# A change to a kernel

A Trainium2 kernel in Tile. Each change is traced through the code before it is run; then its result is given, and at the end why.

## The inputs

From the reference program:

~~~python
D_MODEL = 1024
BATCH = 1
SEQ = 1024
DEPTH = 2
DEC_BATCH = 8
DEC_SEQ = 4
PAST_LEN = 2048
PAGE_SIZE = 128
HEAD_DIM = 64
N_Q_HEADS = 8
N_KV_HEADS = 2
Q_PER_KV = N_Q_HEADS // N_KV_HEADS
ATTN_WIDTH = N_Q_HEADS * HEAD_DIM
KV_WIDTH = N_KV_HEADS * HEAD_DIM
WINDOW = 128
ROPE_THETA = 10000.0
ATTN_SCALE = HEAD_DIM ** -0.5
SSM_HEAD_DIM = 64
N_SSM_HEADS = 16
SSM_WIDTH = N_SSM_HEADS * SSM_HEAD_DIM
N_SSM_GROUPS = 2
HEADS_PER_GROUP = N_SSM_HEADS // N_SSM_GROUPS
D_STATE = 128
CONV_W = 4
CONV_DIM = SSM_WIDTH + 2 * N_SSM_GROUPS * D_STATE
SSD_CHUNK = 128
MIX_WIDTH = ATTN_WIDTH + SSM_WIDTH
SPLITS = [ATTN_WIDTH,
          ATTN_WIDTH + KV_WIDTH,
          ATTN_WIDTH + 2 * KV_WIDTH,
          ATTN_WIDTH + 2 * KV_WIDTH + SSM_WIDTH,
          ATTN_WIDTH + 2 * KV_WIDTH + SSM_WIDTH + CONV_DIM]
IN_PROJ_WIDTH = ATTN_WIDTH + 2 * KV_WIDTH + SSM_WIDTH + CONV_DIM + N_SSM_HEADS
D_FF = -(-8 * D_MODEL // (3 * 256)) * 256
EPS = 1e-6
def setup_inputs(seed: int = 0) -> dict:
    key = jax.random.key(seed)
    ks = jax.random.split(key, 24)
    f32 = jnp.float32
    def nrm(k, shape, scale):
        return jax.random.normal(k, shape, f32) * scale
    n_win = min(WINDOW, PAST_LEN)
    dt0 = jnp.exp(jax.random.uniform(ks[10], (DEPTH, N_SSM_HEADS), f32)
                  * (math.log(0.1) - math.log(0.001)) + math.log(0.001))
    return {
        'x_prompt': nrm(ks[0], (BATCH, SEQ, D_MODEL), 1.0),
        'x_sample': nrm(ks[1], (DEC_BATCH, DEC_SEQ, D_MODEL), 1.0),
        'cache_win_k': nrm(ks[2], (DEPTH, DEC_BATCH, n_win, N_KV_HEADS, HEAD_DIM), 1.0),
        'cache_win_v': nrm(ks[3], (DEPTH, DEC_BATCH, n_win, N_KV_HEADS, HEAD_DIM), 1.0),
        'state_conv': nrm(ks[4], (DEPTH, DEC_BATCH, CONV_W - 1, CONV_DIM), 1.0),
        'state_ssm': nrm(ks[5], (DEPTH, DEC_BATCH, N_SSM_HEADS, SSM_HEAD_DIM, D_STATE), 0.5),
        'norm_mix': 1.0 + nrm(ks[6], (DEPTH, D_MODEL), 0.02),
        'w_in': nrm(ks[7], (DEPTH, D_MODEL, IN_PROJ_WIDTH), D_MODEL ** -0.5),
        'q_norm': 1.0 + nrm(ks[8], (DEPTH, HEAD_DIM), 0.02),
        'k_norm': 1.0 + nrm(ks[9], (DEPTH, HEAD_DIM), 0.02),
        'sinks': nrm(ks[11], (DEPTH, N_Q_HEADS), 0.5),
        'conv_w': nrm(ks[12], (DEPTH, CONV_W, CONV_DIM), CONV_W ** -0.5),
        'conv_b': nrm(ks[13], (DEPTH, CONV_DIM), 0.01),
        'dt_bias': dt0 + jnp.log(-jnp.expm1(-dt0)),
        'a_log': jnp.log(jax.random.uniform(ks[14], (DEPTH, N_SSM_HEADS), f32, 1.0, 16.0)),
        'd_skip': 1.0 + nrm(ks[15], (DEPTH, N_SSM_HEADS), 0.1),
        'ssm_norm': 1.0 + nrm(ks[16], (DEPTH, SSM_WIDTH), 0.02),
        'w_out': nrm(ks[17], (DEPTH, MIX_WIDTH, D_MODEL), MIX_WIDTH ** -0.5),
        'norm_ffn': 1.0 + nrm(ks[18], (DEPTH, D_MODEL), 0.02),
        'w_gate_up': nrm(ks[19], (DEPTH, D_MODEL, 2 * D_FF), D_MODEL ** -0.5),
        'w_down': nrm(ks[20], (DEPTH, D_FF, D_MODEL), D_FF ** -0.5),
    }
def setup_inputs(seed=0):
    import zlib
    import numpy as np
    out = dict(_drawn_inputs(seed))
    spreads = {}
    factors = {'q_norm': 21.354, 'sinks': 42.914, 'conv_b': 2.899, 'ssm_norm': 2.88, 'norm_ffn': 3.295}
    for name, (base, spread) in spreads.items():
        noise = np.random.default_rng([zlib.crc32(name.encode()), seed]).standard_normal(out[name].shape)
        drawn = base * np.exp(spread * noise) if base else spread * noise
        out[name] = __import__('jax').numpy.asarray(drawn.astype(out[name].dtype))
    for name, factor in factors.items():
        out[name] = (out[name] * factor).astype(out[name].dtype)
    return out
~~~

## The kernel

This version passes the check below. Parts that the changes do not touch are left out, as marked.

~~~python
from collections import deque
from contextlib import ExitStack
import numpy as np
import concourse.bass as bass
import concourse.tile as tile
from concourse import mybir
from concourse._compat import with_exitstack
F32 = mybir.dt.float32
F32R = mybir.dt.float32r
I32 = mybir.dt.int32
AF = mybir.ActivationFunctionType
ALU = mybir.AluOpType
AX = mybir.AxisListType
P = 128
L = 2
D = 1024
S = 1024
NB = 8
NS = 32
T = S + NS
TW = 352
NT = 3
# ... lines 23 to 29 left out
IN_ORDER = "d x10 x8 x0 x1 x2 x3 z0 x11 z1 x9 x4 z2 x5 z3 x6 z4 x7 z5 v z6 z7 k q0 q1 q2 q3".split()
# ... lines 31 to 35 left out
def _shape_constants():
    c = {}
    k = np.arange(P)
    c["ident"] = np.eye(P)
# ... lines 40 to 61 left out
    pos = np.concatenate([np.arange(S), np.tile(PAST + np.arange(4), NB)]).astype(np.float32)
# ... lines 63 to 68 left out
class Flow:
# ... lines 70 to 73 left out
    def push(self, name, gen, after=0, needs=()):
        self.open.add(name)
        self.queue.append([name, gen, self.now + after, needs])
    def later(self, f, after=1):
        self.soon.append([after, f])
    def push_slow(self, name, gen, pace=2):
        self.pace = pace
        self.open.add(name)
# ... lines 82 to 102 left out
    def tick(self, n=1):
# ... lines 104 to 114 left out
        if self.slow and self.anchor:
            with self.tc.issue_after(self.anchor.ins):
# ... lines 117 to 124 left out
def tsl(t):
    return slice(t * TW, (t + 1) * TW)
def psl(t):
    return slice(t * TW, min((t + 1) * TW, S))
@with_exitstack
def body(ctx: ExitStack, tc, A, outs):
    nc = tc.nc
    (y_p, y_s, o_wkp, o_wvp, o_convp, o_ssmp, o_wks, o_wvs, o_convs, o_ssms) = outs
    V, SC, G, TE, SY = nc.vector, nc.scalar, nc.gpsimd, nc.tensor, nc.sync
    sb = ctx.enter_context(tc.tile_pool(name="sb", bufs=1))
    ps = ctx.enter_context(tc.tile_pool(name="ps", bufs=1, space=bass.MemoryType.PSUM))
    dr = ctx.enter_context(tc.tile_pool(name="dr", bufs=1, space=bass.MemoryType.DRAM))
    count = [0]
    def mk(tag, shape, dtype=F32, bufs=1):
        count[0] += 1
        return sb.tile(shape, dtype, tag=tag, name=f"{tag}_{count[0]}", bufs=bufs)
    def slot(tag, shape, dtype=F32):
        return mk(tag, shape, dtype, 2 if tag[0] == "F" else 1)
# ... lines 143 to 147 left out
    def pbank():
        return bank("p", 5)
# ... lines 150 to 152 left out
    SY.dma_start(out=cst[:, 0:P], in_=A["const"][:, 0:P])
    gmr = slot("F1", [16, P])
    SC.dma_start(out=gmr, in_=A["norm_mix"].rearrange("l (k p) -> (l k) p", p=P))
# ... lines 156 to 158 left out
    ident, tri, blk, ones = C("ident"), C("tri"), C("blk"), C("ones")
    x = bigs()
    xr = []
    def load_x(b):
        r = slot(("A0", "A1", "A2", "A3", "A4", "A5", "F3", "F3", "F2")[b], [P, D])
        if b < 8:
            SY.dma_start(out=r, in_=A["x_prompt"][0, b * P:(b + 1) * P, :])
        else:
            SY.dma_start(out=r[0:NS], in_=A["x_sample"].rearrange("b t d -> (b t) d"))
        xr.append(r)
    for b in range(3):
        load_x(b)
    s9 = sb.tile([P, 9], F32, name="s9")
    V.memset(s9, 0.0)
    SC.activation(s9, s9, AF.Square)
    vc = sb.tile([P, 176], F32, name="vc")
    pt = pbank()
    TE.transpose(pt[:, 0:16], gmr, ident[0:16, 0:16])
# ... lines 177 to 188 left out
    def split(hi, lo, src, eng=None):
        SC.copy(hi, src)
        if eng is None:
            flip[0] += 1
            eng = V if flip[0] % 2 else G
        eng.tensor_tensor(lo, src, hi.bitcast(F32), op=ALU.subtract)
    wlist, wready, load = deque(), {}, [None]
    def load_next():
# ... lines 197 to 199 left out
        if cw == 16:
            both = mk("whi", [P, nk, 32], F32R, bufs=3)
            SC.copy(both[:, :, 0:16], raw)
            G.tensor_tensor(both[:, :, 16:32], raw, both[:, :, 0:16].bitcast(F32), op=ALU.subtract)
            wready[k] = both, None
            return
        hi = mk("whi", [P, nk, cw], F32R, bufs=3)
        lo = mk("w", [P, nk, cw], F32R, bufs=WB)
        SC.copy(hi, raw)
        G.tensor_tensor(lo, raw, hi.bitcast(F32), op=ALU.subtract)
        wready[k] = hi, lo
# ... lines 211 to 214 left out
    def w_cols(w, l, r0, nk, c0, cw):
        src = w[l, r0:r0 + nk * P, c0:c0 + cw].rearrange("(k p) m -> p k m", p=P)
        return lambda raw: SY.dma_start(out=raw, in_=src)
    def mm3(out, w, c0, cw, xs, nk, start=True, stop=True):
        hi, lo = w
        c = slice(c0, c0 + cw)
        if lo is None:
            for k in range(nk):
                for low in ((0, 1) if k < nk - 1 else (1, 0)):
                    n = 16 if low else 32
                    TE.matmul(out[0:n], lhsT=hi[:, k, 0:n], rhs=xs(k)[low], start=(k == 0 and not low), stop=(k == nk - 1 and not low))
            return
        for k in range(nk):
            xh, xl = xs(k)
            TE.matmul(out, lhsT=hi[:, k, c], rhs=xh, start=(start and k == 0), stop=False)
            TE.matmul(out, lhsT=hi[:, k, c], rhs=xl, start=False, stop=False)
            TE.matmul(out, lhsT=lo[:, k, c], rhs=xh, start=False, stop=(stop and k == nk - 1))
    def act_tiles():
        return ([mk("ahi", [P, KD, TW], F32R, 3) for _ in range(NT)],
                [mk("alo", [P, KD, TW], F32R, 3) for _ in range(NT)])
    def rsqrt(tag, src, n, bufs=2, scale=1.0, room=None):
        p, w = src.shape
        v, y, a = (room[0:p, i] for i in range(3)) if room is not None else (mk(tag + c, [P, w], bufs=bufs)[0:p] for c in "vya")
        V.tensor_scalar(v, src, 1.0 / n, EPS, op0=ALU.mult, op1=ALU.add)
        V.tensor_scalar(y.bitcast(I32), v.bitcast(I32), 1, None, op0=ALU.arith_shift_right)
        V.tensor_scalar(y.bitcast(I32), y.bitcast(I32), -1, 0x5f3759df, op0=ALU.mult, op1=ALU.add)
        for i in range(3):
            V.tensor_tensor(a, y, y, op=ALU.mult)
            V.scalar_tensor_tensor(a, a, -0.5, v, op0=ALU.mult, op1=ALU.mult)
            V.scalar_tensor_tensor(y, a, 1.5, y, op0=ALU.add, op1=ALU.mult)
        if scale != 1.0:
            V.tensor_scalar(y, y, scale, None, op0=ALU.mult)
        return y
    def rstd_of(sq, n):
        w = sq.shape[-1]
        q = w // 4
        pt = pbank()
        for c in range(4):
            TE.matmul(pt[0:q, 16 * c:16 * c + 1], lhsT=sq[:, c * q:(c + 1) * q], rhs=ones[:, 0:1], start=True, stop=True)
        return rsqrt("r4", pt[0:q, 0:64:16], n)
    def on_all(y):
        q = y.shape[0]
        pt = pbank()
        for c in range(4):
            TE.transpose(pt[:, c * q:(c + 1) * q], y[:, c:c + 1].to_broadcast([q, P]), ident[0:q, 0:q])
        return pt[:, 0:4 * q]
    def on_heads(y):
        q = TW // 4
        pt = pbank()
        for a in range(2):
            ye = mk("R", [q, 4, 64], bufs=3)
            V.tensor_copy(ye, y[:, 4 * a:4 * a + 4].unsqueeze(2).to_broadcast([q, 4, 64]))
            for c in range(2):
                TE.transpose(pt[:, (2 * a + c) * q:(2 * a + c + 1) * q], ye[:, 2 * c:2 * c + 2, :].rearrange("p h d -> p (h d)"), ident[0:q, 0:q])
        return pt[:, 0:TW]
    def norm_sq(k, src, acc):
        if k == 0:
            SC.activation(acc, src, AF.Square)
        else:
            sq = mk("nsq", [P, TW], bufs=2)
            SC.activation(sq, src, AF.Square)
            V.tensor_tensor(acc, acc, sq, op=ALU.add)
    def norm_end(x, gcol, u, t, root):
        r = on_all(root)
        for k in range(KD):
            s = mk("nu", [P, TW], bufs=3)
            V.scalar_tensor_tensor(s, x[k][:, tsl(t)], gcol(k), r, op0=ALU.mult, op1=ALU.mult)
            split(u[0][t][:, k, :], u[1][t][:, k, :], s, G if k % 4 else V)
    def accs():
        return [mk("R", [P, 380], bufs=3)[:, 0:TW] for _ in range(NT)]
# ... lines 285 to 288 left out
    def accumulate(x, name, nk, xs, norm=None, after=None):
        def one(m, t, w, c0):
            pt = gbank()
            mm3(pt[:, 0:TW], w, c0, P, xs(t), nk)
            d = x[m][:, tsl(t)]
            flow.anchor = V.tensor_tensor(d, pt[:, 0:TW], d, op=ALU.add)
# ... lines 295 to 298 left out
        for m in range(4 if late else 8):
            w = weights(name + (m,))
            for t in range(NT):
# ... lines 302 to 304 left out
        if late:
            ws = [weights(name + (m,)) for m in (4, 6)]
            for t in range(NT):
                for m in range(4, 8):
                    one(m, t, ws[m // 2 - 2], m % 2 * P)
                if norm:
                    gcol, u, acc = norm
                    def root(t=t):
                        y = rstd_of(acc[t], D)
                        flow.later(lambda: norm_end(x, gcol, u, t, y))
                    flow.later(root)
                else:
                    after(t)
    def spill(x, dst):
# ... lines 319 to 325 stand in the diff
            return w_cols(A["w_in"], l, 0, KD, c0, cw), KD, cw
        def q_cols(i, l=l):
            win = A["w_in"][l].rearrange("(k p) m -> p k m", p=P)
            def fill(raw):
                for g in range(2):
                    c0 = Q0 + g * 256 + i * 64
                    d = SY.dma_start(out=raw[:, :, g * 64:g * 64 + 64], in_=win[:, :, c0:c0 + 64])
                return d
            return fill, KD, P
        def attn_rows(m, n, l=l):
# ... lines 336 to 354 left out
        for ib, nf in enumerate(FBLOCKS):
            for f in range(f0, f0 + nf):
                for part in range(2):
                    wlist.append(((l, "gu", part, f), (w_cols(A["w_gate_up"], l, 0, KD, part * FF + f * P, P), KD, P)))
            for m, n in (LATE if ib == len(FBLOCKS) - 1 else [(m, 1) for m in range(8)]):
                wlist.append(((l, "down", ib, m), (w_cols(A["w_down"], l, f0 * P, nf, m * P, n * P), nf, n * P)))
            f0 += nf
    for _ in range(2):
        load_next()
    for b in range(3, 9):
# ... lines 365 to 405 stand in the diff
    SY.dma_start(out=vrow[0:16], in_=A["norm_ffn"].rearrange("l (k p) -> (l k) p", p=P))
    SY.dma_start(out=vrow[16:32], in_=A["ssm_norm"].rearrange("l (k p) -> (l k) p", p=P))
    SY.dma_start(out=vrow[32:56], in_=A["conv_b"].rearrange("l (k p) -> (l k) p", p=P))
    for hh in range(2):
        SY.dma_start(out=vrow[56:58, hh * 64:hh * 64 + 64], in_=A["q_norm"])
        SY.dma_start(out=vrow[58:60, hh * 64:hh * 64 + 64], in_=A["k_norm"])
    SY.dma_start(out=wrow[0:96], in_=A["conv_w"].rearrange("l w (m p) -> (l w m) p", p=P))
    pt = pbank()
    TE.transpose(pt[:, 0:60], vrow[0:60], ident[0:60, 0:60])
    TE.transpose(pt[:, 80:176], wrow[0:96], ident[0:96, 0:96])
# ... lines 416 to 420 left out
    V.tensor_tensor(twice, ident[0:32, 0:16], ident[0:32, 16:32], op=ALU.add)
    with nc.allow_non_contiguous_dma(reason="a few small vectors"):
        SY.dma_start(out=h16[0:16, 0:2], in_=A["dt_bias"].rearrange("l h -> h l"))
        SY.dma_start(out=h16[0:16, 2:4], in_=A["a_log"].rearrange("l h -> h l"))
        SY.dma_start(out=h16[0:16, 4:6], in_=A["d_skip"].rearrange("l h -> h l"))
        SY.dma_start(out=h16[0:8, 6:8], in_=A["sinks"].rearrange("l h -> h l"))
    bc16 = sb.tile([P, 48], F32, name="bc16")
    SY.dma_start(out=bc16[:, 0:32], in_=A["a_log"].rearrange("l h -> (l h)").partition_broadcast(P))
    SY.dma_start(out=bc16[:, 32:48], in_=A["sinks"].rearrange("l h -> (l h)").partition_broadcast(P))
    SC.activation(h16[:, 2:4], h16[:, 2:4], AF.Exp)
    V.tensor_scalar(h16[:, 2:4], h16[:, 2:4], -1.0, None, op0=ALU.mult)
    SC.activation(bc16[:, 0:32], bc16[:, 0:32], AF.Exp)
    V.tensor_scalar(bc16, bc16, -1.0, None, op0=ALU.mult)
    def sel(j, dtype=F32):
        t = mk("sel", [16, 2, 64], dtype, bufs=2)
        G.tensor_copy(t, ident[0:16, 2 * j:2 * j + 2].unsqueeze(2).to_broadcast([16, 2, 64]))
        return t.rearrange("p h d -> p (h d)")
    dcol = sb.tile([P, 8, 2], F32, name="dcol")
    skc = sb.tile([P, 2, 2], F32, name="skc")
    pt = pbank()
    selk = slot("F2", [8, 2, 8, 4, 4])
    for g in range(2):
        V.tensor_copy(selk[:, g].rearrange("p a i t -> p a (i t)"),
                      ident[0:8, 4 * g:4 * g + 4].unsqueeze(2).to_broadcast([8, 4, 4]).unsqueeze(1).to_broadcast([8, 8, 4, 4]))
# ... lines 445 to 448 left out
    V.tensor_copy(dcol, pt[:, 0:16].rearrange("p (j l) -> p j l", j=8))
    V.tensor_scalar(skc, pt[:, 16:20].rearrange("p (j l) -> p j l", j=2), -1.0, None, op0=ALU.mult)
    spill(x, xd[0])
    for l in range(L):
        def proj(*parts):
            ws = [weights((l, p[0])) for p in parts]
            for t in range(NT):
                for w, p in zip(ws, parts):
                    pt = gbank()
                    mm3(pt[0:max(p[1], 32), 0:TW], w, 0, p[1], halves(u)(t), KD)
                    p[2](t, pt)
# ... lines 460 to 466 stand in the diff
            zx, s1, s2, s3 = (t[:, i, 0:W] for t in (t1, t2) for i in range(2))
            V.memset(zx[:, P:W], 0.0)
            pt = pbank()
            for c in range(8):
                TE.matmul(pt[:, c * 16:(c + 1) * 16], lhsT=dtT[:, c * P:(c + 1) * P], rhs=twice, start=True, stop=True)
            TE.matmul(pt[0:16, P:W], lhsT=twice, rhs=dtT[:, S:T], start=True, stop=True)
            V.tensor_copy(zx[:, 0:P].rearrange("p (h c) -> p h c", h=16), pt[:, 0:P].rearrange("p (c h) -> p h c", h=16))
            V.tensor_copy(zx[0:16, P:W], pt[0:16, P:W])
            V.scalar_tensor_tensor(s1, zx, -1.0, zx, op0=ALU.mult, op1=ALU.min)
            SC.activation(s1, s1, AF.Exp)
            V.tensor_scalar(s2, s1, 2.0, None, op0=ALU.add)
            V.reciprocal(s2, s2)
            V.tensor_tensor(s1, s1, s2, op=ALU.mult)
            V.tensor_tensor(s2, s1, s1, op=ALU.mult)
            V.tensor_scalar(s3, s2, 1.0 / 17.0, None, op0=ALU.mult)
            for n in (15, 13, 11, 9, 7, 5, 3):
                V.scalar_tensor_tensor(s3, s3, 1.0 / n, s2, op0=ALU.add, op1=ALU.mult)
            V.scalar_tensor_tensor(s3, s3, 1.0, s1, op0=ALU.add, op1=ALU.mult)
            V.tensor_scalar(s1, zx, 0.0, None, op0=ALU.max)
            V.scalar_tensor_tensor(dt, s3, 2.0, s1, op0=ALU.mult, op1=ALU.add)
            dtA = s1[:, 0:P]
            V.tensor_tensor(dtA.rearrange("p (h c) -> p h c", h=16), dt[:, 0:P].rearrange("p (h c) -> p h c", h=16),
                            bc16[:, l * 16:l * 16 + 16].unsqueeze(2).to_broadcast([P, 16, 8]), op=ALU.mult)
            yield 3
# ... lines 491 to 497 stand in the diff
            SC.activation(endx, pt[:, P:2 * P], AF.Exp)
# ... lines 499 to 507 stand in the diff
            for t in range(1, 4):
                V.tensor_tensor(sac[:, :, t:t + 1], sac[:, :, t:t + 1], sac[:, :, t - 1:t], op=ALU.add)
            sr = mk("nsq", [16, 96 + P], bufs=2)
            V.tensor_copy(sr[:, 0:32], dts)
            V.tensor_tensor(sr[:, 32:64].rearrange("p (b t) -> p b t", t=4), sac[:, :, 3:4].to_broadcast([16, NB, 4]), sac, op=ALU.subtract)
            SC.activation(sr[:, 32:64], sr[:, 32:64], AF.Exp)
            V.tensor_tensor(sr[:, 32:64], sr[:, 32:64], dts, op=ALU.mult)
            SC.activation(sr[:, 64:96], sac.rearrange("p b t -> p (b t)"), AF.Exp)
            s4 = sr[:, 96:96 + P].rearrange("p (b q s) -> p b q s", b=NB, q=4)
            for q in range(4):
                V.tensor_tensor(s4[:, :, q, :], sac[:, :, q:q + 1].to_broadcast([16, NB, 4]), sac, op=ALU.subtract)
            V.tensor_scalar(sr[:, 96:], sr[:, 96:], 0.0, None, op0=ALU.min)
            SC.activation(sr[:, 96:], sr[:, 96:], AF.Exp)
            V.tensor_tensor(sr[:, 96:], sr[:, 96:], C("m4")[0:16], op=ALU.mult)
            split(srh, srl, sr, V)
            yield
        cstT = mk("cstT", [P, 12, 24])
        pt = pbank()
        for i in range(2):
            csr = slot("F1", [24, 768])
            SY.dma_start(out=csr, in_=A["state_conv"][l, :, :, i * 768:i * 768 + 768].rearrange("b t c -> (b t) c"))
            for m in range(6):
                TE.transpose(pt[:, (i * 6 + m) * 24:(i * 6 + m + 1) * 24], csr[:, m * P:(m + 1) * P], ident[0:24, 0:24])
        V.tensor_copy(cstT.rearrange("p m c -> p (m c)"), pt[:, 0:288])
        rc = mk("rc", [P, 12, 27])
        def conv(m, dst):
            prev = [None]
            def evac(t, pt):
                n = min(TW, S - t * TW)
                R = mk("R", [P, 380], bufs=3)
                if t == 0:
                    G.memset(R[:, 0:3], 0.0)
                else:
                    V.tensor_copy(R[:, 0:3], prev[0][:, TW:TW + 3])
                prev[0] = R
                SC.copy(R[:, 3:3 + n], pt[:, 0:n])
                todo = [(dst[:, psl(t)], lambda w: R[:, w:w + n])]
                if n < TW:
                    Rs = R[:, 3 + n:59 + n].rearrange("p (b t) -> p b t", t=7)
                    V.tensor_copy(Rs[:, :, 0:3], cstT[:, m, :].rearrange("p (b t) -> p b t", t=3))
                    SC.copy(Rs[:, :, 3:7], pt[:, n:TW].rearrange("p (b t) -> p b t", t=4))
                    todo.append((dst[:, S:T].rearrange("p (b t) -> p b t", t=4), lambda w: Rs[:, :, w:w + 4]))
                    G.tensor_copy(rc[:, m, 0:3], R[:, n:n + 3])
                    G.tensor_copy(rc[:, m, 3:27].rearrange("p (b t) -> p b t", t=3), Rs[:, :, 4:7])
                for d, r in todo:
                    SC.activation(d, r(0), AF.Identity, bias=c_b(l, m), scale=c_w(l, 0, m))
                    for w in range(1, 4):
                        flow.anchor = V.scalar_tensor_tensor(d, r(w), c_w(l, w, m), d, op0=ALU.mult, op1=ALU.add)
                SC.activation(dst[:, tsl(t)], dst[:, tsl(t)], AF.Silu)
            return f"x{m}", P, evac
        def smalls(tag):
            return mk(tag, [P, 8, NS])
        xs3 = mk("xs3", [P, 3, 8, NS])
        xss, xdts, eacs = (xs3[:, i] for i in range(3))
        yin, yit, zs = (smalls(n) for n in ("yin", "yit", "zs"))
        xdds = mk("xdds", [P, 8, NS], bufs=2)
# ... lines 564 to 566 left out
        def prep(g, ct, bt):
            bk = slot("A1", [P, 8, P])
            cm = slot("A2", [P, 8, P])
            cbs = mk("cbs", [P, P])
            groups[g] = (ct, bk, cm, cbs)
            for h in range(2):
                pt = pbank()
                p2 = pbank()
                for c in range(4):
                    sl = slice((h * 4 + c) * P, (h * 4 + c + 1) * P)
                    TE.transpose(pt[:, c * P:(c + 1) * P], bt[:, sl], ident)
                    TE.matmul(p2[:, c * P:(c + 1) * P], lhsT=bt[:, sl], rhs=ct[:, sl], start=True, stop=True)
                SC.copy(bk[:, h * 4:h * 4 + 4, :], pt.rearrange("p (c n) -> p c n", c=4))
                V.tensor_tensor(cm[:, h * 4:h * 4 + 4, :], p2.rearrange("p (c n) -> p c n", c=4),
                                tri.unsqueeze(1).to_broadcast([P, 4, P]), op=ALU.mult)
                yield
            pr = mk("nu", [P, NB, 4, 4], bufs=3)
            for b in range(NB):
                bs = slice(S + b * 4, S + b * 4 + 4)
                V.tensor_tensor(pr[:, b], ct[:, bs].unsqueeze(2).to_broadcast([P, 4, 4]),
                                bt[:, bs].unsqueeze(1).to_broadcast([P, 4, 4]), op=ALU.mult)
            pt = pbank()
            TE.transpose(pt[0:NS, 0:P], bt[:, S:T], ident)
            tok = mk("nu", [NS, P], bufs=3)
            V.tensor_copy(tok, pt[0:NS, 0:P])
            SY.dma_start(out=cbd[l][g], in_=tok)
            pt = pbank()
            TE.matmul(pt[:, 0:P], lhsT=ones, rhs=pr.rearrange("p b q s -> p (b q s)"), start=True, stop=True)
            V.tensor_copy(cbs, pt[:, 0:P])
            yield
        def ssd(j):
# ... lines 598 to 608 stand in the diff
                xd2 = xds[hf] = slot("F3", [P, 2, 4, 2, 64])
                for i, src in ((1, wdec), (0, dt)):
# ... lines 611 to 625 stand in the diff
                pS = pbank()
                for c in range(4):
                    TE.matmul(pS[:, c * P:(c + 1) * P], lhsT=bk[:, hf * 4 + c, :],
                              rhs=xd2[:, 1, c].rearrange("p h d -> p (h d)"), start=True, stop=True)
                for c in range(4):
                    ci = hf * 4 + c
                    if ci == 0:
                        V.tensor_copy(H[:, 0, :], pS[:, 0:P])
                    else:
                        for hh in range(2):
                            cc = (2 * j + hh) * 8 + ci
                            hs = slice(hh * 64, hh * 64 + 64)
                            V.scalar_tensor_tensor(H[:, ci, hs], H[:, ci - 1, hs], endx[:, cc:cc + 1],
# ... lines 639 to 663 stand in the diff
            SC.copy(ho, pt[:, 0:P])
            SY.dma_start(out=o_ssmp[l, 0, 2 * j:2 * j + 2].rearrange("h p n -> (h p) n"), in_=ho)
            yield
        def ssd_samples(j):
            G.tensor_copy(xss[:, j, :], ys[j][:, S:T])
            se = sel(j, F32R)
            yield
            cbs = groups[j // 4][3]
            pt = pbank()
            TE.matmul(pt[:, 0:96 + P], lhsT=se, rhs=srh, start=True, stop=False)
# ... lines 674 to 680 left out
            V.tensor_tensor(mb, mb, xdts[:, j, :].rearrange("p (b s) -> p b s", s=4).unsqueeze(2).to_broadcast([P, NB, 4, 4]), op=ALU.mult)
            V.tensor_reduce(yit[:, j, :], mb.rearrange("p b q s -> p (b q) s"), axis=AX.X, op=ALU.add)
        def both(j):
            s = ssd_samples(j)
            for i, _ in enumerate(ssd(j)):
# ... lines 686 to 690 left out
        def stream(g):
            ct = groups[g][0]
            for q in range(2):
                for jp in range(2):
# ... lines 695 to 700 left out
                    for h in range(2):
                        pt = pbank()
                        for i in range(4):
                            TE.transpose(pt[:, i * P:(i + 1) * P], sc[:, 2 * h + i // 2, i % 2, :], ident)
                        SC.copy(sc[:, 2 * h:2 * h + 2], pt.rearrange("p (b j m) -> p b j m", b=2, j=2))
                        yield
                    pt = pbank()
                    for b in range(4):
                        TE.matmul(pt[32 * b:32 * b + 32, 0:2 * P], lhsT=ct[:, S:T], rhs=sc[:, b].rearrange("p j m -> p (j m)"),
                                  start=True, stop=True, tile_position=(0, 32 * b))
                    y4 = mk("nsq", [P, 2, P], bufs=2)
                    SC.copy(y4.rearrange("p j m -> p (j m)"), pt[:, 0:2 * P])
                    yield
                    pt = pbank()
                    for j in range(2):
                        TE.transpose(pt[:, j * 256:j * 256 + P], y4[:, j, :], ident)
# ... lines 717 to 720 left out
        def zgate(j):
            if j % 4 == 0:
                gaccs[j // 4] = slot("A3", [P, T])
            y, gacc = ys[j], gaccs[j // 4]
            def evac(t, pt):
                flow.need(f"ssd{j}")
                n = min(TW, S - t * TW)
# ... lines 728 to 733 left out
                if j % 4 == 0:
                    SC.activation(ga, ysl, AF.Square)
                else:
                    SC.activation(sz[:, 0:n], ysl, AF.Square)
                    G.tensor_tensor(ga, ga, sz[:, 0:n], op=ALU.add)
            return f"z{j}", P, evac
        def gnorm(g):
# ... lines 741 to 743 left out
            y = rsqrt("rk", pt[:, 0:P:16], 512)
            yield 3
            for h in range(2):
                r = pbank()
                for c in range(4):
                    TE.transpose(r[:, c * P:(c + 1) * P], y[:, 4 * h + c:4 * h + c + 1].to_broadcast([P, P]), ident)
                sl = slice(h * 512, h * 512 + 512)
                for j in range(4 * g, 4 * g + 4):
                    V.scalar_tensor_tensor(ys[j][:, sl], ys[j][:, sl], g_ssm(l, j), r, op0=ALU.mult, op1=ALU.mult)
                yield
        def xs(j):
            ys.append(mk("big", [P, T], bufs=8))
            proj(conv(j, ys[j]))
            flow.push(f"ssd{j}", both(j), 2, (f"ssd{j - 1}", "steps", f"prep{j // 4}"))
        def z(j):
            proj(zgate(j))
# ... lines 760 to 768 stand in the diff
        flow.push_slow("str0", stream(0))
        with tc.issue_after(load[0].ins):
            SY.dma_start(out=o_wks[l, :, 0:124], in_=A["cache_win_k"][l, :, 4:128])
            SY.dma_start(out=o_wvs[l, :, 0:124], in_=A["cache_win_v"][l, :, 4:128])
        xs(2)
        xs(3)
        z(0)
        ct = slot("A5", [P, T])
        bt = mk("big", [P, T], bufs=8)
        proj(conv(11, ct))
        z(1)
        proj(conv(9, bt))
        flow.push("prep1", prep(1, ct, bt), 2, ("ssd3",))
# ... lines 782 to 791 left out
        vT = slot("A0", [P, T])
        proj(("v", P, lambda t, pt: SC.copy(vT[:, tsl(t)], pt[:, 0:TW])))
# ... lines 794 to 796 left out
        vtok = slot("A1", [P, 8, P])
        vsm = mk("vsm", [NS, P])
        def vtoks():
            for h in range(2):
                pt = pbank()
                for c in range(4):
                    TE.transpose(pt[:, c * P:(c + 1) * P], vT[:, (h * 4 + c) * P:(h * 4 + c + 1) * P], ident)
                SC.copy(vtok[:, h * 4:h * 4 + 4, :], pt.rearrange("p (c n) -> p c n", c=4))
            pt = pbank()
            TE.transpose(pt[0:NS, 0:P], vT[:, S:T], ident)
            V.tensor_copy(vsm, pt[0:NS, 0:P])
        vtoks()
        cos = slot("F1", [P, T])
        sin = slot("F1", [P, T])
        SY.dma_start(out=cos, in_=A["cs"][0])
        SY.dma_start(out=sin, in_=A["cs"][1])
        rq = mk("rq", [P, 4, 8, 2])
        pq = []
        def rope(d, t):
            rot = mk("nu", [P, TW], bufs=3)
            for b in range(4):
                s = b ^ 1
                SC.copy(rot[b * 32:b * 32 + 32], d[s * 32:s * 32 + 32])
            V.tensor_tensor(d, d, cos[:, tsl(t)], op=ALU.mult)
            G.tensor_tensor(rot, rot, sin[:, tsl(t)], op=ALU.mult)
            V.tensor_tensor(d, d, rot, op=ALU.add)
        ksum = []
        def kproj(t, pt):
            sq = mk("nsq", [P, TW], bufs=2)
            d = kT[:, tsl(t)]
            SC.activation(sq, pt[:, 0:TW], AF.Square)
            SC.copy(d, pt[:, 0:TW])
            def rest():
# ... lines 830 to 832 left out
                for c in range(4):
                    o = 8 * t + 2 * c
                    TE.matmul(ksum[0][0:q, o:o + 2], lhsT=sq[:, c * q:(c + 1) * q], rhs=blk[:, 0:P:64], start=True, stop=True)
                if t == 2:
                    flow.push("kn", knorm(rsqrt("r8", ksum[0][0:q, 0:24], 64)))
            flow.later(rest, 0)
        def knorm(y):
            yield
            for t in range(NT):
# ... lines 842 to 845 left out
        def qproj(i):
            def evac(t, pt):
                sq = mk("nsq", [P, TW], bufs=2)
                d = qT[i][:, tsl(t)]
                SC.activation(sq, pt[:, 0:TW], AF.Square)
                SC.activation(d, pt[:, 0:TW], AF.Copy, scale=g_q(l))
                def rest():
# ... lines 853 to 855 left out
                    a, end = t * TW, min((t + 1) * TW, S)
                    while a < end:
# ... lines 858 to 860 left out
                        TE.matmul(p[r0:r0 + m, o:o + 2], lhsT=sq[:, a - t * TW:a - t * TW + m], rhs=blk[:, 0:P:64], start=True, stop=True)
                        a += m
                    if t == 2:
                        TE.matmul(p[:, 64 + NS * i:64 + NS * i + NS], lhsT=blk, rhs=sq[:, S - 2 * TW:TW], start=True, stop=True)
# ... lines 865 to 867 left out
        def qnorm():
            y = rsqrt("rq", pq[0][:, 0:64 + 4 * NS], 64, room=slot("F2", [P, 3, 64 + 4 * NS]))
            V.tensor_scalar(rq.rearrange("p i n g -> p (i n g)"), y[:, 0:64], -0.125, None, op0=ALU.mult)
            for i in range(4):
                ds = qT[i][:, S:T]
                V.tensor_tensor(ds, ds, y[:, 64 + NS * i:64 + NS * i + NS], op=ALU.mult)
            qs = sample["qs"] = mk("qs", [P, NB, 2, 4, 4])
            V.memset(qs, 0.0)
            for i in range(4):
                V.tensor_copy(qs[:, :, 0, i, :], qT[i][:, S:T].rearrange("p (b t) -> p b t", t=4))
            yield
        def sample_y():
            V.tensor_tensor(yin, yin, eacs, op=ALU.mult)
            V.tensor_tensor(yin, yin, yit, op=ALU.add)
            for j in range(8):
                V.scalar_tensor_tensor(yin[:, j, :], xss[:, j, :], dcol[:, j, l:l + 1], yin[:, j, :], op0=ALU.mult, op1=ALU.add)
            V.tensor_tensor(yin, yin, zs, op=ALU.mult)
            V.tensor_tensor(yit, yin, yin, op=ALU.mult)
            gs = mk("gs", [P, 2, NS])
            for g in range(2):
                V.tensor_reduce(gs[:, g, :], yit[:, 4 * g:4 * g + 4, :].rearrange("p j t -> p t j"), axis=AX.X, op=ALU.add)
            yield
            pt = pbank()
            TE.matmul(pt[:, 0:2 * NS], lhsT=ones, rhs=gs.rearrange("p g t -> p (g t)"), start=True, stop=True)
            r = rsqrt("rg", pt[:, 0:2 * NS], 512, 1)
            for j in range(8):
                V.scalar_tensor_tensor(ys[j][:, S:T], yin[:, j, :], g_ssm(l, j), r[:, (j // 4) * NS:(j // 4 + 1) * NS], op0=ALU.mult, op1=ALU.mult)
            yield
        sample = {}
        def caches():
            kc = slot("F2", [P, NB, P])
            SY.dma_start(out=kc, in_=A["cache_win_k"][l].rearrange("b k g d -> k b (g d)"))
            vcc = sample["vcc"] = slot("F3", [P, NB, P])
            SY.dma_start(out=vcc, in_=A["cache_win_v"][l].rearrange("b k g d -> k b (g d)"))
            yield 4
            kcT = sample["kcT"] = slot("F3", [P, NB, P])
            for h in range(2):
                pt = pbank()
                for c in range(4):
                    TE.transpose(pt[:, c * P:(c + 1) * P], kc[:, h * 4 + c, :], ident)
                SC.copy(kcT[:, h * 4:h * 4 + 4, :], pt.rearrange("p (c k) -> p c k", c=4))
            yield
            for n, c0 in ((P, S - P), (NS, S)):
                pt = pbank()
                TE.transpose(pt[0:n, 0:P], kT[:, c0:c0 + n], ident)
# ... lines 913 to 922 left out
        def conv_states():
            for i in range(3):
                pt = pbank()
                for m in range(4):
                    TE.transpose(pt[0:27, m * P:(m + 1) * P], rc[:, i * 4 + m, :], ident)
                ro = slot("F2", [27, 512])
# ... lines 929 to 932 left out
        kT = slot("A0", [P, T])
        proj(("k", P, kproj))
        flow.push("cs", conv_states())
        qT = [slot(tag, [P, T]) for tag in ("A2", "A4", "A5", "A3")]
        proj(qproj(0))
        flow.need("str0", "str1")
        flow.push("sy", sample_y())
        proj(qproj(1))
# ... lines 941 to 944 left out
        def mixed(t, pt):
            q3[2](t, pt)
            for j in range(8):
                split(mix[0][t][:, j, :], mix[1][t][:, j, :], ys[j][:, tsl(t)])
        proj(qproj(2), ("q3", P, mixed))
# ... lines 950 to 953 left out
        def score(s, ps, keep, scale, sink, m):
            V.tensor_tensor_reduce(s, ps, keep, scale, sink, ALU.add, ALU.min, m)
        def softmax(s, m, sc):
            n, w = s.shape[1:3]
            den = mk("sd", [P, 4], bufs=2)
            for i in range(n):
                SC.activation(s[:, i], s[:, i], AF.Exp, bias=m[:, i:i + 1], scale=-1.0, accum_out=den[:, i:i + 1])
# ... lines 961 to 968 left out
        def halves_of(n):
            b = slice(n * P, (n + 1) * P)
            qs2 = mk("sc", [P, 8, P], F32R) if n else None
            for g in range(2):
                r, o = slice(64 * g, 64 * g + 64), slice(64 - 64 * g, 128 - 64 * g)
                for i in range(4 if n else 0):
                    SC.copy(qs2[r, 4 * g + i, :], qT[i][r, b])
                    G.tensor_tensor(qs2[o, 4 * g + i, :], qT[i][r, b], qs2[r, 4 * g + i, :].bitcast(F32), op=ALU.subtract)
                SC.copy(kring[r, g, n % 2, :], kT[r, b])
                G.tensor_copy(kring[o, g, n % 2, :], kT[r, b])
                for rr in (r, o):
                    G.tensor_tensor(klow[g][rr, n % 2, :], kT[r, b], kring[r, g, n % 2, :].bitcast(F32), op=ALU.subtract)
            return qs2
        def scores(n, qs2):
            w = 256 if n else P
            for g in range(2):
                r = slice(64 * g, 64 * g + 64)
                s = S_[n, g] = slot(("F1", "F2")[g], [P, 4, 257])
                m = mk("sm", [P, 4], bufs=2)
                G.tensor_copy(s[:, :, w], sinkb[:, 4 * g:4 * g + 4])
                for i2 in range(2):
                    pt = pbank()
                    for i in range(2):
# ... lines 992 to 998 left out
                        c0 = P * (n % 2)
                        score(s[:, h, 0:w], out, mask[:, c0:c0 + w], rq[:, h, n, g:g + 1],
                              sinkb[:, 4 * g + h:4 * g + h + 1], m[:, h:h + 1])
                softmax(s[:, :, 0:w + 1], m, V)
        def transp(n):
            for g in range(2):
                s = S_.pop((n, g))
                pT = PT_[n, g] = slot("F3", [P, 2, 4, P])
                for h in range(len(places(n))):
                    pt = pbank()
                    for i in range(4):
                        TE.transpose(pt[:, i * P:(i + 1) * P], s[:, i, h * P:(h + 1) * P], ident)
                    (V.tensor_copy if g else SC.copy)(pT[:, h], pt.rearrange("p (i q) -> p i q", i=4))
        def pv(n):
            po = pbank()
            blocks = places(n)
            for h, kb in enumerate(blocks):
                for g in range(2):
                    TE.matmul(po[64 * g:64 * g + 64, :], lhsT=vtok[:, kb, 64 * g:64 * g + 64],
                              rhs=PT_[n, g][:, h].rearrange("p i q -> p (i q)"), start=(h == 0), stop=(h == len(blocks) - 1))
            for i in range(4):
                (V.tensor_copy if i % 2 else SC.copy)(qT[i][:, n * P:(n + 1) * P], po[:, i * P:(i + 1) * P])
# ... lines 1021 to 1036 left out
        def sample_scores():
            ss = sample["ss"] = slot("F2", [P, 4, 161])
            qs, kcT = sample["qs"], sample["kcT"]
            G.tensor_copy(ss[:, :, 160].rearrange("p (g b) -> p g b", g=2), skc[:, :, l:l + 1].to_broadcast([P, 2, 2]))
            m = mk("sm", [P, 4], bufs=2)
            for g in range(2):
                r = slice(64 * g, 64 * g + 64)
                pt = pbank()
                for bh in range(2):
                    for bb in range(4):
                        b = bh * 4 + bb
                        lq = qs[r, b].rearrange("p a i t -> p (a i t)")
                        for c0, rhs in ((0, kcT[r, b, :]), (P, kT[r, S:T])):
                            c0 += bh * 160
                            TE.matmul(pt[32 * bb:32 * bb + 32, c0:c0 + rhs.shape[-1]], lhsT=lq, rhs=rhs, start=True, stop=True,
# ... lines 1052 to 1056 left out
        def sample_attention():
# ... lines 1058 to 1061 left out
            for a in range(4):
                TE.transpose(p1[:, a * P:(a + 1) * P], ss[:, a, 0:P], ident)
                TE.transpose(p2[0:NS, a * P:(a + 1) * P], ss[:, a, P:160], ident)
            pcn = slot("F3", [P, 2, 4, P])
            SC.copy(pcn[:, 0], p1.rearrange("p (a q) -> p a q", a=4))
# ... lines 1067 to 1069 left out
            for g in range(2):
                gsl = slice(64 * g, 64 * g + 64)
                TE.matmul(po[gsl, 0:2 * P], lhsT=vsm[:, gsl], rhs=pcn[0:NS, 1, 2 * g:2 * g + 2, :].rearrange("p a q -> p (a q)"), start=True, stop=False)
                for b in range(NB):
                    a, c0 = b // 4, 32 * (b % 4)
# ... lines 1075 to 1106 left out
        roots = {}
        def root(t):
            roots[t] = rstd_of(acc[t], D)
        for m in range(8):
            w = weights((l, "attn", m))
            for t in range(NT):
# ... lines 1113 to 1116 left out
                hi = u[0][t][:, m, :]
# ... lines 1118 to 1121 left out
                else:
                    sq = mk("nsq", [P, TW], bufs=2)
# ... lines 1124 to 1183 left out
        for ib, nf in enumerate(FBLOCKS):
            hs = []
            for i in range(nf):
                hh = slot(f"A{i}", [P, T], F32R)
# ... lines 1188 to 1208 left out
def build(nc, shapes):
    A = {n: nc.dram_tensor(f"in_{n}_dram", s, F32, kind="ExternalInput").ap() for n, s in shapes.items()}
# ... lines 1211 to 1222 left out
~~~

## The check

Each version is built for the chip and then run in the instruction-level simulator with its race detector on. The run must end, and the outputs must be finite and agree with the reference within bounds. A version can fail by a data race, a semaphore race, a deadlock, NaN or inf, wrong values, a read of memory that it has not written, or a refusal by the build. The simulator fills memory that was never written with NaN and refuses most reads of bytes that still belong to an earlier tile. Tile gives a tile its slot at its first write; tiles of one tag take their slots in the order in which the code first writes them, while other ready work may be reordered; a deadlock over slots is found when the kernel is built.

## Change 1, to the kernel above

~~~diff
--- before.py
+++ after.py
@@ -319,7 +319,7 @@
         for k in range(KD):
             SY.dma_start(out=dst[k * P:(k + 1) * P, :], in_=x[k])
     xd = [dr.tile([D, T], F32, name=f"xd{l}") for l in range(L)]
-    acd = [dr.tile([16, S], F32, name=f"acd{l}") for l in range(L)]
+    acd = [dr.tile([2, 16, S], F32, name=f"acd{l}") for l in range(L)]
     cbd = [dr.tile([2, NS, P], F32, name=f"cbd{l}") for l in range(L)]
     for l in range(L):
         def win_cols(c0, cw=P, l=l):
@@ -365,41 +365,27 @@
         load_x(b)
     u = act_tiles()
     rb = slot("F2", [P, T])
-    sizes = [[P if b < 8 else NS for b in range(3 * t, 3 * t + 3)] for t in range(NT)]
-    def blocks(t):
-        return slice(3 * t * P, 3 * t * P + sum(sizes[t]))
-    def rows_to_columns(t, src):
-        pt = pbank()
-        for i, m in enumerate(sizes[t]):
-            TE.transpose(pt[:, i * P:i * P + m], src(i)[0:m], ident[0:m, 0:m])
-        return pt[:, 0:sum(sizes[t])]
-    def roots(t):
-        for i, m in enumerate(sizes[t]):
+    for t in range(NT):
+        bs = range(3 * t, 3 * t + 3)
+        n = [P if b < 8 else NS for b in bs]
+        c0, w = 3 * t * P, sum(n)
+        for b, m in zip(bs, n):
             sq = slot("F1", [P, D])
-            SC.activation(sq[0:m], xr[3 * t + i][0:m], AF.Square, accum_out=s9[0:m, 3 * t + i:3 * t + i + 1])
-        return rsqrt("r3", s9[:, 3 * t:3 * t + 3], D, bufs=2)
-    def columns(t):
+            SC.activation(sq[0:m], xr[b][0:m], AF.Square, accum_out=s9[0:m, b:b + 1])
+        def rows_to_columns(src):
+            pt = pbank()
+            for i, m in enumerate(n):
+                TE.transpose(pt[:, i * P:i * P + m], src(i)[0:m], ident[0:m, 0:m])
+            return pt[:, 0:w]
         for k in range(KD):
-            pt = rows_to_columns(t, lambda i: xr[3 * t + i][:, k * P:(k + 1) * P])
-            (SC.copy if k % 2 and t else V.tensor_copy)(x[k][:, blocks(t)], pt)
-    def first_norm(t, y):
-        SC.copy(rb[:, blocks(t)], rows_to_columns(t, lambda i: y[:, i:i + 1].to_broadcast([P, P])))
+            pt = rows_to_columns(lambda i: xr[3 * t + i][:, k * P:(k + 1) * P])
+            (SC.copy if k % 2 and t else V.tensor_copy)(x[k][:, c0:c0 + w], pt)
+        y = rsqrt("r3", s9[:, 3 * t:3 * t + 3], D, bufs=1)
+        SC.copy(rb[:, c0:c0 + w], rows_to_columns(lambda i: y[:, i:i + 1].to_broadcast([P, P])))
         for k in range(KD):
             s = mk("nu", [P, TW], bufs=3)
             V.scalar_tensor_tensor(s, x[k][:, tsl(t)], g_mix(0, k), rb[:, tsl(t)], op0=ALU.mult, op1=ALU.mult)
-            hi = SC.copy(u[0][t][:, k, :], s)
-            (V if k % 4 == 3 or (k % 2 and t == 0) else G).tensor_tensor(u[1][t][:, k, :], s, u[0][t][:, k, :].bitcast(F32), op=ALU.subtract)
-        return hi
-    y = roots(0)
-    columns(0)
-    y1 = roots(1)
-    hi = first_norm(0, y)
-    columns(1)
-    with tc.issue_after(hi.ins):
-        y2 = roots(2)
-    first_norm(1, y1)
-    columns(2)
-    first_norm(2, y2)
+            split(u[0][t][:, k, :], u[1][t][:, k, :], s, V if k % 4 == 3 else G)
     vrow = slot("F1", [P, P])
     wrow = slot("F1", [P, P])
     SY.dma_start(out=cst[:, P:], in_=A["const"][:, P:])
@@ -460,7 +446,7 @@
                     flow.tick()
         dtT = slot("A4", [32, T])
         W = P + NS
-        dt, acum, wdec, endx = mk("dt", [P, W]), mk("acum", [P, P]), mk("wdec", [P, P]), mk("endx", [P, P])
+        dt, nacum, wdec, endx = mk("dt", [P, W]), mk("acum", [P, P]), mk("wdec", [P, P]), mk("endx", [P, P])
         srh, srl = mk("sr", [16, 96 + P], F32R), mk("qs", [16, 96 + P], F32R)
         def steps():
             t1, t2 = (mk("nsq", [P, 2, TW // 2], bufs=2) for _ in range(2))
@@ -491,7 +477,9 @@
             pt = pbank()
             TE.matmul(pt[:, 0:P], lhsT=tri, rhs=dtA, start=True, stop=True)
             TE.matmul(pt[:, P:2 * P], lhsT=ones, rhs=dtA, start=True, stop=True)
+            acum = zx[:, 0:P]
             V.tensor_copy(acum, pt[:, 0:P])
+            V.tensor_scalar(nacum, acum, -1.0, None, op0=ALU.mult)
             V.tensor_tensor(wdec, pt[:, P:2 * P], acum, op=ALU.subtract)
             SC.activation(wdec, wdec, AF.Exp)
             V.tensor_tensor(wdec, wdec, dt[:, 0:P], op=ALU.mult)
@@ -499,9 +487,11 @@
             yield 2
             pt = pbank()
             TE.transpose(pt[:, 0:P], acum, ident)
-            acT = s2[:, 0:P]
+            acT, eacT = s2[:, 0:P], s3[:, 0:P]
             V.tensor_copy(acT, pt[:, 0:P])
-            SY.dma_start(out=acd[l].rearrange("h (c q) -> (h c) q", q=P), in_=acT)
+            SY.dma_start(out=acd[l][0].rearrange("h (c q) -> (h c) q", q=P), in_=acT)
+            SC.activation(eacT, pt[:, 0:P], AF.Exp)
+            SY.dma_start(out=acd[l][1].rearrange("h (c q) -> (h c) q", q=P), in_=eacT)
             dts = dt[0:16, P:W]
             sac = mk("sac", [16, NB, 4])
             V.tensor_scalar(sac.rearrange("p b t -> p (b t)"), dts, h16[0:16, 2 + l:3 + l], None, op0=ALU.mult)
@@ -598,11 +588,15 @@
             g, y = j // 4, ys[j]
             ct, bk, cm, cbs = groups[g]
             H = slot("A4", [P, 8, P])
-            bcs, tts, xds, pys = {}, {}, {}, {}
+            tts, xds = {}, {}
+            ea = slot("F2", [P, S])
             for hf in range(2):
                 sl = slice(hf * 512, hf * 512 + 512)
-                bc = bcs[hf] = slot("F1", [P, 2, 512])
-                SY.dma_start(out=bc, in_=acd[l][2 * j:2 * j + 2, sl].partition_broadcast(P))
+                tt = tts[hf] = slot("F1", [P, 2, 512])
+                SY.dma_start(out=tt, in_=acd[l][0, 2 * j:2 * j + 2, sl].partition_broadcast(P))
+                if hf:
+                    for hh in range(2):
+                        SY.dma_start(out=ea[hh * 64:hh * 64 + 64], in_=acd[l][1, 2 * j + hh].partition_broadcast(64))
                 px = pbank()
                 for c in range(4):
                     TE.transpose(px[:, c * P:(c + 1) * P], y[:, (hf * 4 + c) * P:(hf * 4 + c + 1) * P], ident)
@@ -611,15 +605,12 @@
                     v = src[:, 2 * j * 8:2 * j * 8 + 16].rearrange("p (h c) -> p c h", h=2)[:, hf * 4:hf * 4 + 4, :]
                     V.tensor_tensor(xd2[:, i], px.rearrange("p (c h d) -> p c h d", c=4, h=2),
                                     v.unsqueeze(3).to_broadcast([P, 4, 2, 64]), op=ALU.mult)
-                tt = tts[hf] = slot("F2", [P, 2, 512])
                 for hh in range(2):
                     for c in range(4):
                         cc = (2 * j + hh) * 8 + hf * 4 + c
-                        SC.activation(tt[:, hh, c * P:(c + 1) * P], bc[:, hh, c * P:(c + 1) * P], AF.Relu, bias=acum[:, cc:cc + 1], scale=-1.0)
-                SC.activation(tt, tt, AF.Exp, scale=-1.0)
-                SC.activation(bc, bc, AF.Exp)
-                G.tensor_tensor(bc, bc, ct[:, sl].unsqueeze(1).to_broadcast([P, 2, 512]), op=ALU.mult)
-                V.tensor_tensor(tt, tt, cm[:, hf * 4:hf * 4 + 4, :].rearrange("p c q -> p (c q)").unsqueeze(1).to_broadcast([P, 2, 512]), op=ALU.mult)
+                        SC.activation(tt[:, hh, c * P:(c + 1) * P], tt[:, hh, c * P:(c + 1) * P], AF.Exp, bias=nacum[:, cc:cc + 1])
+                V.scalar_tensor_tensor(tt, tt, 1.0, cm[:, hf * 4:hf * 4 + 4, :].rearrange("p c q -> p (c q)").unsqueeze(1).to_broadcast([P, 2, 512]),
+                                       op0=ALU.min, op1=ALU.mult)
                 yield
             for hf in range(2):
                 xd2 = xds[hf]
@@ -639,25 +630,23 @@
                                                    pS[:, c * P + hh * 64:c * P + hh * 64 + 64], op0=ALU.mult, op1=ALU.add)
             yield
             for hf in range(2):
+                sl = slice(hf * 512, hf * 512 + 512)
                 tt, xd2 = tts[hf], xds[hf]
-                py = pys[hf] = pbank()
+                py = pbank()
                 for c in range(4):
                     q = slice(c * P, (c + 1) * P)
                     for hh in range(2):
-                        TE.matmul(py[hh * 64:hh * 64 + 64, q], lhsT=xd2[:, 0, c, hh, :], rhs=tt[:, hh, q],
-                                  start=(c == 0), stop=False)
+                        TE.matmul(py[hh * 64:hh * 64 + 64, q], lhsT=xd2[:, 0, c, hh, :], rhs=tt[:, hh, q], start=True, stop=True)
+                V.scalar_tensor_tensor(y[:, sl], y[:, sl], dcol[:, j, l:l + 1], py, op0=ALU.mult, op1=ALU.add)
             yield
             for hf in range(2):
-                sl = slice(hf * 512, hf * 512 + 512)
-                py, bc = pys[hf], bcs[hf]
-                for c in range(4):
+                sl = slice(hf * 512 if hf else P, hf * 512 + 512)
+                py = pbank()
+                for c in range(0 if hf else 1, 4):
                     ci = hf * 4 + c
-                    q = slice(c * P, (c + 1) * P)
-                    for hh in range(2):
-                        if ci:
-                            TE.matmul(py[hh * 64:hh * 64 + 64, q], lhsT=H[:, ci - 1, hh * 64:hh * 64 + 64], rhs=bc[:, hh, q],
-                                      start=False, stop=(c == 3))
-                V.scalar_tensor_tensor(y[:, sl], y[:, sl], dcol[:, j, l:l + 1], py, op0=ALU.mult, op1=ALU.add)
+                    TE.matmul(py[:, c * P:(c + 1) * P], lhsT=H[:, ci - 1, :], rhs=ct[:, ci * P:(ci + 1) * P], start=True, stop=True)
+                V.tensor_tensor(ea[:, sl], py[:, 0 if hf else P:], ea[:, sl], op=ALU.mult)
+                G.tensor_tensor(y[:, sl], y[:, sl], ea[:, sl], op=ALU.add)
             pt = pbank()
             TE.transpose(pt[:, 0:P], H[:, 7, :], ident)
             ho = mk("ho", [P, P])
@@ -760,9 +749,8 @@
         ct = slot("A0", [P, T])
         bt = mk("big", [P, T], bufs=8)
         proj(("d", 16, lambda t, pt: V.tensor_scalar(dtT[:, tsl(t)], pt[0:32, 0:TW], h16[:, l:l + 1], None, op0=ALU.add)),
-             conv(10, ct))
+             conv(10, ct), conv(8, bt))
         flow.push("steps", steps())
-        proj(conv(8, bt))
         flow.push("prep0", prep(0, ct, bt), 2)
         xs(0)
         xs(1)
~~~

### Trace

1. Hunks in order.
 - `acd` grows to `[2, 16, S]` in DRAM.
 - The first norm becomes one loop over `t`: tags F1 (`sq`), F2 (`rb`), `nu`, `r3` with bufs=1. An `issue_after` goes.
 - `acum` in tag "acum" becomes `nacum`.
 - In `steps`, `acum` moves into `zx[:, 0:P]`, `nacum` is written, and `eacT` in `s3` is stored to `acd[l][1]`.
 - `ssd` phase 1: `tt` takes F1, `ea` takes F2, and Relu followed by Exp becomes one Exp with bias `nacum`, then `min` 1.0 times `cm`.
 - `ssd` phases 3 and 4: intra-chunk and inter-chunk products use separate banks; `ea` scales the second.
 - `conv(8, bt)` joins the projection of `d` and `conv(10, ct)`.

2. First norm. At t=0 `n`=[128,128,128], c0=0, w=384; at t=1 c0=384; at t=2 `n`=[128,128,32], c0=768, w=288, ending at 1056=T. `tsl(t)` covers 0..352, 352..704 and 704..1056, each inside columns already written. Are the unset rows of `s9` column 8 read? `V.memset(s9, 0.0)` wrote them, and `src(i)[0:m]` takes only 32 rows of `y` there. The lambdas run inside their own trip, so late binding of `t` and `n` is harmless. `split` receives an engine and keeps the same residual arithmetic. The removed `issue_after` only steered order; the data dependencies are tracked from the accesses.

3. Three-part projection. Three `whi` tiles are live against bufs=3, and two `w` tiles, since `d` returns `both, None`. The lines of `weights` and the value of `WB` are left out. The `late` branch already holds two `hi`/`lo` pairs, so two `w` tiles fit. A prefetched fourth `whi` waits for the `d` matmuls, which need only `u` and the first `whi`; no printed edge leads from them back to the prefetch. Key order d, x10, x8 matches `IN_ORDER`.

4. Tag R with bufs=3: R10(t0), R8(t0), R10(t1), then R8(t1) takes the slot of R10(t0). Its last read is `V.tensor_copy(R[:, 0:3], prev[0][:, TW:TW + 3])` in the evac of conv 10 at t=1, written before R8(t1). No circle forms. `bt` takes a "big" slot after `spill` has been written into the program, as before.

5. `steps`. `zx`, `s1` are halves of `t1`; `s2`, `s3` of `t2`. Does `acum` overwrite a live `zx`? The last reader is `V.tensor_scalar(s1, zx, 0.0, ...)`, earlier on the same tile and tracked. `dtA` in `s1` is untouched. The later `sr` takes the slot of `t1` once the transpose of `acum` has finished, and that transpose is written before `sr`. `s3` is dead after `dt` is formed, so `eacT` is free to use it. `eacT` and `acT` read one bank from ScalarE and VectorE; the tracker serializes same-bank pairs of two engines. `nacum` is written before any `ssd`, which needs "steps".

6. DRAM shapes: `acd[l][0, 2*j:2*j+2, sl]` is [2,512] and fills `tt` [128,2,512]; `acd[l][1, 2*j+hh]` is [1024] and fills 64 rows of `ea`. Both halves are stored in (h c) q order from rows ordered (h c). All 128 partitions of `ea` are filled.

7. PSUM, intra: each (c, hh) product is now `start=True, stop=True`. Per the PSUM page of the Trainium skill, a first matmul clears bits over its bank and quadrants while data stays. Nothing accumulates into `py` afterwards, so the four column blocks survive; VectorE then adds `y * dcol`.

8. PSUM, inter: for hf=0, c=1..3 write columns 128..511; the read is `py[:, P:]`, 384 wide, against `ea[:, 128:512]`. For hf=1, c=0..3 write 512 columns and all are read; the last is ci=7 with `H[:, 6, :]`. Unwritten columns 0..127 of the first bank are skipped. VectorE has one PSUM input; GpSimd adds SBUF operands only. The algebra holds: exp(acum) depends on head and q only, so scaling after the product equals scaling `ct` before it.

9. Slots in `ssd`: two `tt` tiles use both F1 slots, one `ea` uses F2, so F2 demand falls. Yields per head stay at five. In hf=0 and hf=1, `tt` is written by its DMA, rewritten by Exp in place, then by VectorE.

10. Range of the new Exp. Removed: `AF.Relu, bias=acum..., scale=-1.0`, then `AF.Exp, scale=-1.0`; that kept the argument at or below zero. New: `SC.activation(tt..., AF.Exp, bias=nacum...)` evaluates exp(acum_q - acum_s) over the full 128×128 square. Where q < s the argument is positive. How large does it become? `a_log` gives rates of 1 to 16, `dt_bias` gives a base step of 0.001 to 0.1, and the projected input adds roughly unit-variance noise, which raises the mean step by about 1.6. A head with rate 10 and base 0.06 decays about 128·10·0.06·1.6 ≈ 123 over a chunk, above 88.7, where fp32 exp overflows. Among 32 heads several such are expected. So +inf in `tt` at q near 0 and s near 127 is all but certain.

11. Does that inf reach an output? `op0=ALU.min` with 1.0 turns it into 1, and `op1=ALU.mult` by `cm`, zero there through `tri`, gives 0. No inf·0 arises, so y is finite and right. What remains is the Exp result itself, written to SBUF as inf. The sample path caps with `V.tensor_scalar(sr[:, 96:], sr[:, 96:], 0.0, None, op0=ALU.min)` before its Exp, so there overflow never exists. The Trainium skill does not say whether an overflowed intermediate is refused; the failure list names NaN or inf without limiting it to outputs.

12. Weighing: layout, slots, banks, order and algebra close. The only fault found is the overflow in step 10, near certain on every schedule, arising in the first decaying heads of layer 0. If only outputs are tested, the `min` in step 11 makes it harmless and the version passes. The forecast leans narrowly to the intermediate inf being caught.

Verdict before the run: it produces NaN or inf (chance of passing: 46 in 100).

### Result

The version produced NaN or inf.

~~~text
NonfiniteError: dt.float32@F1_241_1530_set:[[1024, 128], [1, 128]]_acted has 487 nonfinite elements, 2.972412109375%
~~~

## Trying a fix

Step 10 found this fault: `F1_241` is a `tt` tile, the 1024-element row is `[2, 512]`, and 487 of one 128×128 block's 16384 Exp results are nonfinite. The argument must be capped before Exp; `nacum` allows that in one VectorE add and min.

~~~diff
--- before.py
+++ after.py
@@ -609,5 +609,6 @@
                     for c in range(4):
                         cc = (2 * j + hh) * 8 + hf * 4 + c
-                        SC.activation(tt[:, hh, c * P:(c + 1) * P], tt[:, hh, c * P:(c + 1) * P], AF.Exp, bias=nacum[:, cc:cc + 1])
+                        V.tensor_scalar(tt[:, hh, c * P:(c + 1) * P], tt[:, hh, c * P:(c + 1) * P], nacum[:, cc:cc + 1], 0.0, op0=ALU.add, op1=ALU.min)
+                SC.activation(tt, tt, AF.Exp)
                 V.scalar_tensor_tensor(tt, tt, 1.0, cm[:, hf * 4:hf * 4 + 4, :].rearrange("p c q -> p (c q)").unsqueeze(1).to_broadcast([P, 2, 512]),
                                        op0=ALU.min, op1=ALU.mult)
~~~

Every Exp argument in `tt` is now at most zero, so the result stays near or below 1, while entries with q at or after s keep their value up to rounding. No tile, slot or bank is added; VectorE and ScalarE rewrite `tt` in place and in tracked order. `eacT` takes only nonpositive sums. The remaining risk is a later fault hidden behind the first, perhaps in the left-out lines or the separate inter-chunk product, whose algebra closes. Chance of passing: 88 in 100.

The patched version passed the check.

The pass confirms that capping the sum at 0.0 before `AF.Exp` removes the overflow; the patched version was not run on a chip. The patch cures the fault and adds no order beyond its own data. It gives up the bias fused into Exp: `nacum` is now added in a separate VectorE pass. The later `op0=ALU.min` with 1.0 stays, though hardly needed. The change's other hunks passed with it, but none was tested alone.

## Why change 1 failed

The deciding rule comes from the message: the check refuses a nonfinite activation result on the way, not only in an output. Before the change, `AF.Relu` ahead of `AF.Exp, scale=-1.0` kept these arguments at or below zero.

By the code's arithmetic a chip would likely not be harmed: `min` turns an inf into 1, and `cm` is zero there.

The trace in hindsight. Step 10 decided it, and it holds: its estimate 128·10·0.06·1.6 = 122.9 exceeds 88.7. Step 11 rightly found that `min` and `cm` hide the inf from y; its open doubt, whether an overflowed intermediate is refused, is settled by the message. The rate, base step and noise of step 10 were estimates; the message confirms the overflow but not which head or layer. Step 3 rested partly on left-out lines (`weights`, `WB`), and its clause that the `d` matmuls need only `u` and the first `whi` is too strong: each product also writes the PSUM bank that `pt = gbank()` gives it, and a bank that is used again waits for the reads of its earlier product. This played no part in the failure. The patched version keeps the three-part projection and the separate banks, and passes with them in the simulator.

To carry over. When a clamp is moved from before an exponential to after it, bound the unclamped argument over the masked half as well: the check refuses an inf in the activation's own result, even if the next instruction removes it.
